# A change to a kernel

A Trainium2 kernel in Tile for eight cores. Each change is traced through the code before it is run; then its result is given, and at the end why.

## The inputs

From the reference program:

~~~python
D_MODEL = 1024
BATCH = 1
SEQ = 1024
DEPTH = 1
D_MIX = D_MODEL
NSA_HEADS = 8
NSA_KV_GROUPS = 2
NSA_HEAD_DIM = 64
NSA_HPG = NSA_HEADS // NSA_KV_GROUPS
CMP_BLOCK = 32
CMP_STRIDE = 16
CMP_HIDDEN = 256
SLC_BLOCK = 64
SLC_TOPK = 8
WINDOW = 512
FORCE_SCORE = 1e4
GLA_HEADS = 4
GLA_DK = 64
GLA_DV = 128
GLA_GATE_RANK = 16
GLA_TAU = 16.0
GLA_CHUNK = 64
ROPE_THETA = 500000.0
ROT_DIM = NSA_HEAD_DIM // 4
D_FF = 2816
CONV_W = 3
EPS = 1e-6
Q_BLOCK = 64
NEG = -1e30
NSA_Q_W = NSA_HEADS * NSA_HEAD_DIM
NSA_KV_W = NSA_KV_GROUPS * NSA_HEAD_DIM
GLA_QK_W = GLA_HEADS * GLA_DK
GLA_V_W = GLA_HEADS * GLA_DV
IN_SPLITS = [NSA_Q_W, 6 * NSA_KV_W, 3 * NSA_HEADS, GLA_QK_W, GLA_QK_W, GLA_V_W, GLA_GATE_RANK, GLA_V_W]
D_IN = sum(IN_SPLITS)
kernel_name = 'hymba_nsa_gla_convffn_block'
_drawn_inputs = setup_float32
def setup_float32(seed: int = 0) -> dict:
    key = jax.random.key(0)
    ks = jax.random.split(key, 24)
    L = DEPTH
    def nrm(k, shape, scale):
        return jax.random.normal(k, shape, jnp.float32) * scale
    def gain(k, shape):
        return 1.0 + 0.05 * jax.random.normal(k, shape, jnp.float32)
    cmp_in = CMP_BLOCK * NSA_HEAD_DIM
    return {
        'x': nrm(ks[0], (BATCH, SEQ, D_MODEL), 1.0),
        'attn_norm': gain(ks[1], (L, D_MODEL)),
        'w_in': nrm(ks[2], (L, D_MODEL, D_IN), D_MODEL ** -0.5),
        'nsa_q_norm': gain(ks[3], (L, NSA_HEAD_DIM)),
        'nsa_k_norm': gain(ks[4], (L, 3, NSA_HEAD_DIM)),
        'cmp_pos_k': nrm(ks[5], (L, CMP_BLOCK, NSA_HEAD_DIM), 0.1),
        'cmp_pos_v': nrm(ks[6], (L, CMP_BLOCK, NSA_HEAD_DIM), 0.1),
        'cmp_w1_k': nrm(ks[7], (L, cmp_in, CMP_HIDDEN), cmp_in ** -0.5),
        'cmp_w2_k': nrm(ks[8], (L, CMP_HIDDEN, NSA_HEAD_DIM), CMP_HIDDEN ** -0.5),
        'cmp_w1_v': nrm(ks[9], (L, cmp_in, CMP_HIDDEN), cmp_in ** -0.5),
        'cmp_w2_v': nrm(ks[10], (L, CMP_HIDDEN, NSA_HEAD_DIM), CMP_HIDDEN ** -0.5),
        'gla_w_gate2': nrm(ks[11], (L, GLA_GATE_RANK, GLA_QK_W), GLA_GATE_RANK ** -0.5),
        'gla_b_gate': nrm(ks[12], (L, GLA_QK_W), 0.1),
        'gla_out_norm': gain(ks[13], (L, GLA_DV)),
        'w_out': nrm(ks[14], (L, D_MIX, D_MODEL), D_MIX ** -0.5),
        'ffn_norm': gain(ks[15], (L, D_MODEL)),
        'w_up': nrm(ks[16], (L, D_MODEL, 2 * D_FF), D_MODEL ** -0.5),
        'conv_w': nrm(ks[17], (L, CONV_W, 2 * D_FF), CONV_W ** -0.5),
        'conv_b': nrm(ks[18], (L, 2 * D_FF), 0.02),
        'w_down': nrm(ks[19], (L, D_FF, D_MODEL), D_FF ** -0.5),
    }
def setup_float32(seed=0):
    import zlib
    import numpy as np
    out = dict(_drawn_inputs(seed))
    spreads = {}
    factors = {'nsa_q_norm': 8.0,
     'nsa_k_norm': 8.0,
     'cmp_pos_k': 8.0,
     'cmp_pos_v': 2.749,
     'gla_b_gate': 3.028,
     'conv_b': 4.15,
     'gla_out_norm': 2.921}
    for name, (base, spread) in spreads.items():
        noise = np.random.default_rng([zlib.crc32(name.encode()), seed]).standard_normal(out[name].shape)
        drawn = base * np.exp(spread * noise) if base else spread * noise
        out[name] = __import__('jax').numpy.asarray(drawn.astype(out[name].dtype))
    for name, factor in factors.items():
        out[name] = (out[name] * factor).astype(out[name].dtype)
    return out
def setup_inputs():
    return {k: jnp.asarray(v).astype(jnp.bfloat16) for k, v in setup_float32(0).items()}
~~~

## The kernel

This version passes the check below.

~~~python
import ml_dtypes
import numpy as np
import concourse.bass as bass
import concourse.tile as tile
from concourse import mybir
BF = mybir.dt.bfloat16
FP = mybir.dt.float32
HF = mybir.dt.float16
AF = mybir.ActivationFunctionType
ALU = mybir.AluOpType
AX = mybir.AxisListType
ALL = ("core_a", "core_b", "hbm")
RG = [list(range(8))]
NEG = -1e30
SELNEG = -60000.0
EPS = 1e-6
DFF = 2816
def input_shard_spec():
    return {
        "gla_w_gate2": (None, None, ("core_a", "core_b")),
        "gla_b_gate": (None, ("core_a", "core_b")),
        "gla_out_norm": (None, "hbm"),
    }
def _tables():
    t = np.arange(1024)
    inv = 500000.0 ** (-np.arange(8, dtype=np.float64) / 8)
    def rope(pos):
        ang = pos[:, None].astype(np.float32) * inv[None, :].astype(np.float32)
        c, s = np.cos(ang), np.sin(ang)
        return np.concatenate([c, c], 1), np.concatenate([-s, s], 1)
    c, s = rope(t)
    cs = np.stack([c, s], 1).reshape(8, 128, 2, 16).transpose(1, 0, 2, 3)
    cc, sc = rope(np.arange(64) * 16 + 31)
    csc = np.stack([cc, sc], 1)
    q = t.reshape(8, 128).T
    n = np.arange(64)
    mc = np.where((16 * n[None, None, :] + 31 <= q[:, :, None]) & (n < 63)[None, None, :], 0.0, NEG)
    valid = (q >= 31).astype(np.float32)
    j = np.arange(16)[None, None, :]
    cur = (q // 64)[:, :, None]
    forced = (j == 0) | (j == cur) | (j == cur - 1)
    causal = j * 64 <= q[:, :, None]
    m1 = np.where(causal & ~forced, 1.0, 0.0)
    m2 = np.where(causal, np.where(forced, 1e4, 0.0), -1.0)
    a = np.arange(128)
    le = a[None, :] <= a[:, None]
    md = np.where(le, 0.0, NEG)
    me = np.where(le, NEG, 0.0)
    masks = np.stack([md, me, md.T, me.T], 1)
    gm = ((a[:, None] // 64 == a[None, :] // 64) & (a[:, None] <= a[None, :])).astype(np.float32)
    ident = np.eye(128, dtype=np.float32)
    f32 = np.concatenate([cs.reshape(128, -1), valid], 1).astype(np.float32)
    b16 = np.concatenate([ident, masks.reshape(128, -1), gm, m1.reshape(128, -1), m2.reshape(128, -1), mc.reshape(128, -1)], 1)
    b16 = b16.astype(ml_dtypes.bfloat16)
    aug = np.zeros((18, 1024), np.float16)
    aug[:16] = (t[None, :] // 64 == np.arange(16)[:, None])
    aug[16:] = 1.0
    sel2 = np.zeros((8, 2, 130), ml_dtypes.bfloat16)
    sel2[1:, 0, 0] = 1.0
    sel2[1:, 1, 1] = 1.0
    return f32, b16, csc.astype(np.float32), aug, sel2
def kernel(tc: tile.TileContext, ins: dict, outs: list) -> None:
    nc = tc.nc
    pid = nc.partition_id()
    grp = pid // 4
    pair = pid // 2
    V, S, G, T = nc.vector, nc.scalar, nc.gpsimd, nc.tensor
    f32, b16, csc_np, aug_np, sel2_np = _tables()
    d_f32 = nc.inline_tensor(f32, name="tab_a")
    d_b16 = nc.inline_tensor(b16, name="tab_b")
    d_csc = nc.inline_tensor(csc_np.reshape(64, 32), name="tab_c")
    d_aug = nc.inline_tensor(aug_np, name="tab_d")
    d_sel2 = nc.inline_tensor(sel2_np, name="tab_e")
    win = ins["w_in"][0].rearrange("(k p) c -> p k c", p=128)
    wup_d = ins["w_up"][0].rearrange("(k p) c -> p k c", p=128)
    wdn_d = ins["w_down"][0].rearrange("(k p) c -> p k c", p=128)
    x_d = ins["x"][0]
    out_d = outs[0][0]
    NOSYNC = mybir.DependencyInfo(mybir.DependencyClass.NoSync, mybir.DependencyReason.DATA)
    SYNC = mybir.DependencyInfo(mybir.DependencyClass.Sync, mybir.DependencyReason.DATA)
    P0 = tc.sbuf_pool(name="p0", bufs=1)
    p0 = P0.__enter__()
    BG = tc.sbuf_pool(name="bigpool", bufs=1)
    bg = BG.__enter__()
    PS = tc.psum_pool(name="ps", bufs=2)
    ps = PS.__enter__()
    def bt(kb, shape, dt, name, bufs=1):
        return bg.tile(shape, dt, name=name, offset=int(kb * 1024), bufs=bufs)
    def psum_mm(name="mm"):
        return ps.tile([128, 512], FP, name=name, tag="mm")
    def psum_tp(dt, cols):
        return ps.tile([128, cols], dt, name="tp", tag="tp")
    def psum_big():
        return ps.tile([128, 1024], FP, name="big", tag="big")
    wout = p0.tile([128, 8, 1024], BF, name="wout")
    xo = p0.tile([128, 1024], BF, name="xo")
    xh = p0.tile([2, 1024], BF, name="xh")
    recv = p0.tile([128, 8, 130], BF, name="recv")
    identb = p0.tile([128, 128], BF, name="identb")
    identh = p0.tile([128, 128], HF, name="identh")
    onesb = p0.tile([128, 128], BF, name="onesb")
    sel2b = p0.tile([2, 130], BF, name="sel2b")
    cwT = p0.tile([128, 176], FP, name="cwT")
    gT = p0.tile([128, 17], FP, name="gT")
    epsb = p0.tile([128, 1], FP, name="epsb")
    nc.scalar.preload_act_table_set("natural_log_exp_and_others")
    w1 = bt(16, [128, 32, 256], BF, "w1")
    wnr = bt(32, [128, 8, 467], BF, "wnr")
    wtr = bt(39.5, [128, 8, 256], BF, "wtr")
    xT = [bt(48 + 8 * a, [128, 8, 512], HF, f"xT{a}") for a in range(2)]
    wn = bt(64, [128, 8, 467], HF, "wn")
    wt = bt(71.5, [128, 8, 256], HF, "wt")
    KK = bt(75.5, [128, 1056], BF, "KK")
    tabA = bt(95, [128, f32.shape[1]], FP, "tabA")
    mcmp = bt(101.5, [128, 512], BF, "mcmp")
    tabM = bt(108, [128, 896], BF, "tabM")
    small = p0.tile([16, 128], BF, name="small")
    def wload(dst, col, n):
        return dst, win[:, :, bass.ds(col, n)] if not isinstance(col, int) else win[:, :, col:col + n]
    nc.scalar.dma_start(out=identb[:], in_=d_b16[:, 0:128])
    nc.scalar.dma_start(out=small[0:8, :], in_=ins["attn_norm"][0].rearrange("(k p) -> k p", p=128))
    nc.scalar.dma_start(out=small[8:16, :], in_=ins["ffn_norm"][0].rearrange("(k p) -> k p", p=128))
    nc.sync.dma_start(out=xo[:], in_=x_d[bass.ds(pid * 128, 128), :])
    nc.sync.dma_start(*wload(wnr[:, :, 0:64], pid * 64, 64))
    nc.sync.dma_start(*wload(wtr[:, :, 0:64], grp * 64 + 512, 64))
    nc.sync.dma_start(*wload(wtr[:, :, 64:128], grp * 64 + 640, 64))
    gb = p0.tile([128, 4, 64], BF, name="gb")
    nc.scalar.dma_start(out=gb[:, 0, :], in_=ins["nsa_q_norm"][0].partition_broadcast(128))
    nc.scalar.dma_start(out=gb[:, 1:4, :], in_=ins["nsa_k_norm"][0].partition_broadcast(128))
    chain = []
    def bulk(out, in_):
        i = nc.sync.dma_start(out=out, in_=in_)
        if len(chain) >= 3:
            tc.add_manual_dep(i.ins, chain[-3].ins.name, SYNC, reason="bulk loads in flight")
        chain.append(i)
    w1k = ins["cmp_w1_k"][0].rearrange("(l d) h -> d l h", d=64)
    w1v = ins["cmp_w1_v"][0].rearrange("(l d) h -> d l h", d=64)
    nc.sync.dma_start(out=w1[0:64, 0:16], in_=w1k[:, 0:16])
    nc.sync.dma_start(out=w1[64:128, 0:16], in_=w1v[:, 0:16])
    pe = p0.tile([32, 128], BF, name="pe")
    nc.sync.dma_start(out=pe[:, 0:64], in_=ins["cmp_pos_k"][0])
    nc.sync.dma_start(out=pe[:, 64:128], in_=ins["cmp_pos_v"][0])
    nc.sync.dma_start(out=tabA[:], in_=d_f32[:])
    wup = [None] * 11
    wdn = [None] * 11
    def load_u(i):
        wup[i] = bt(8 * i, [128, 8, 2, 256], BF, f"wup{i}")
        for h in range(2):
            bulk(wup[i][:, :, h, :], wup_d[:, :, h * DFF + i * 256:h * DFF + (i + 1) * 256])
    def load_d(i):
        wdn[i] = bt(88 + 4 * i, [128, 2, 1024], BF, f"wdn{i}")
        bulk(wdn[i][:], wdn_d[:, 2 * i:2 * i + 2, :])
    V.tensor_copy(identh[:], identb[:])
    masks = tabM[:, 0:512].rearrange("p (a b) -> p a b", a=4)
    gmask = tabM[:, 512:640]
    sm1 = tabM[:, 640:768]
    sm2 = tabM[:, 768:896]
    cs = tabA[:, 0:256].rearrange("p (t a b) -> p t a b", t=8, a=2)
    valid = tabA[:, 256:264]
    G.memset(onesb[:], 1.0)
    V.memset(epsb[:], EPS)
    rst = bt(150, [128, 8, 64], BF, "rst")
    G.memset(rst[:], 1.0)
    G.memset(rst[:, :, 0:1], 0.0)
    bm = p0.tile([128, 8, 16], FP, name="bm")
    G.memset(bm[:], NEG)
    pt = psum_tp(BF, 1024)
    T.transpose(pt[:, 0:16], small[0:16, :], identb[0:16, 0:16])
    V.tensor_copy(gT[:, 0:16], pt[:, 0:16])
    def warm(n, after):
        pw = psum_tp(FP, 512)
        for _ in range(n):
            m = T.matmul(pw[:], lhsT=identb[:], rhs=xo[:, 0:512], start=True, stop=True)
            tc.add_manual_dep(m.ins, after.ins.name, NOSYNC, reason="keeps the array busy")
    def wscale(w, wr, a, b):
        for k in range(8):
            i = V.tensor_scalar(out=w[:, k, a:b], in0=wr[:, k, a:b], scalar1=gT[:, k:k + 1], scalar2=None, op0=ALU.mult)
        return i
    ssx = p0.tile([128, 2], FP, name="ssx")
    xn = bt(44, [128, 1024], HF, "xn")
    xs = bt(46, [128, 2, 512], HF, "xs")
    S.activation(out=xn[:], in_=xo[:], func=AF.Square, accum_out=ssx[:, 0:1])
    S.activation(out=ssx[:, 1:2], in_=ssx[:, 0:1], func=AF.Ln, scale=1.0 / 1024, bias=epsb[:])
    S.activation(out=ssx[:, 1:2], in_=ssx[:, 1:2], func=AF.Exp, scale=-0.5)
    with tc.collective(replica_groups=RG, shared_outs=[xT[0][:], xT[1][:]], sems=2) as cc:
        incs = []
        for a in range(2):
            V.tensor_scalar(out=xn[:, a * 512:(a + 1) * 512], in0=xo[:, a * 512:(a + 1) * 512], scalar1=ssx[:, 1:2], scalar2=None, op0=ALU.mult)
            pt = psum_tp(HF, 512)
            for k in range(4):
                tr = T.transpose(pt[:, k * 128:(k + 1) * 128], xn[:, (a * 4 + k) * 128:(a * 4 + k + 1) * 128], identh[:])
            xs_done = V.tensor_copy(xs[:, a, :], pt[:])
            incs.append(cc.remote_dma_broadcast_einops(xT[a][:], xs[:, a, :], remote_sem=cc.sems[a], repeat="R p f -> S p R f"))
        for a in range(2):
            cc.wait_inc(cc.sems[a], incs[a], acquire=[xT[a][:]])
    warm(11, tr)
    def xk(k, t0, t1):
        v = xT[k // 4][:, t0:t1, (k % 4) * 128:(k % 4 + 1) * 128]
        return v[:, 0, :] if t1 == t0 + 1 else v
    vaug = bt(126, [128, 8, 2, 65], BF, "vaug")
    misc = bt(128.25, [128, 8, 147], BF, "misc")
    G.memset(vaug[:, :, :, 64:65], 1.0)
    pq = psum_big()
    def proj_q(t):
        for k in range(8):
            T.matmul(pq[:, t * 64:(t + 1) * 64], lhsT=xk(k, t, t + 1), rhs=wn[:, k, 0:64], start=(k == 0), stop=(k == 7))
    zq = bt(78, [128, 8, 64], FP, "zq")
    sqq = bt(80, [128, 8, 64], FP, "sqq")
    zgk = bt(82, [128, 8, 128], FP, "zgk")
    sqk = bt(86, [128, 8, 128], FP, "sqk")
    znk = bt(90, [128, 8, 2, 64], HF, "znk")
    tq = bt(92, [128, 2, 8, 1, 16], FP, "tq")
    tk = bt(93, [128, 2, 8, 2, 16], FP, "tk")
    qaw = bt(122, [128, 8, 128], HF, "qaw")
    qas = bt(124, [128, 8, 128], HF, "qas")
    G.memset(qaw[:, :, 64:128], 0.0)
    G.memset(qas[:, :, 64:128], 0.0)
    ss3 = p0.tile([128, 24], FP, name="ss3")
    def norm_rope(r, sq, zg, zz, c1, c2, csl, na):
        n = 4 * na
        V.tensor_reduce(out=r, in_=sq, op=ALU.add, axis=AX.X)
        S.activation(out=r, in_=r, func=AF.Ln, scale=1.0 / 64, bias=epsb[:])
        S.activation(out=r, in_=r, func=AF.Exp, scale=-0.5)
        V.tensor_tensor(out=zz, in0=zg, in1=r.rearrange("p (t a) -> p t a", a=na).unsqueeze(3).to_broadcast([128, 4, na, 64]), op=ALU.mult)
        V.tensor_tensor(out=c1, in0=zz[:, :, :, 0:16], in1=csl[:, :, 0, :].unsqueeze(2).to_broadcast([128, 4, na, 16]), op=ALU.mult)
        V.tensor_tensor(out=c2[:, :, :, 0:8], in0=zz[:, :, :, 8:16], in1=csl[:, :, 1, 0:8].unsqueeze(2).to_broadcast([128, 4, na, 8]), op=ALU.mult)
        V.tensor_tensor(out=c2[:, :, :, 8:16], in0=zz[:, :, :, 0:8], in1=csl[:, :, 1, 8:16].unsqueeze(2).to_broadcast([128, 4, na, 8]), op=ALU.mult)
        return V.tensor_tensor(out=zz[:, :, :, 0:16], in0=c1, in1=c2, op=ALU.add)
    def qnorm(h):
        t0, t1 = 4 * h, 4 * h + 4
        pv = pq[:, t0 * 64:t1 * 64].rearrange("p (t d) -> p t d", t=4)
        S.activation(out=sqq[:, t0:t1, :], in_=pv, func=AF.Square)
        V.tensor_tensor(out=zq[:, t0:t1, :], in0=pv, in1=g32[:, 0, :].unsqueeze(1).to_broadcast([128, 4, 64]), op=ALU.mult)
        r = norm_rope(ss3[:, 4 * h:4 * h + 4], sqq[:, t0:t1, :], zq[:, t0:t1, :].unsqueeze(2), qaw[:, t0:t1, 0:64].unsqueeze(2),
                  tq[:, 0, t0:t1], tq[:, 1, t0:t1], cs[:, t0:t1], 1)
        G.tensor_copy(qas[:, t0:t1, 0:64], qaw[:, t0:t1, 0:64])
        return r
    def knorm(h):
        t0, t1 = 4 * h, 4 * h + 4
        norm_rope(ss3[:, 8 + 8 * h:16 + 8 * h], sqk[:, t0:t1, :].rearrange("p t (a d) -> p (t a) d", a=2),
                  zgk[:, t0:t1, :].rearrange("p t (a d) -> p t a d", a=2), znk[:, t0:t1],
                  tk[:, 0, t0:t1], tk[:, 1, t0:t1], cs[:, t0:t1], 2)
    def proj_N(t):
        pm = psum_mm()
        for k in range(8):
            T.matmul(pm[:, 0:403], lhsT=xk(k, t, t + 1), rhs=wn[:, k, 64:467], start=(k == 0), stop=(k == 7))
        S.activation(out=sqk[:, t, :], in_=pm[:, 0:128], func=AF.Square)
        V.tensor_tensor(out=zgk[:, t, :], in0=pm[:, 0:128], in1=g32[:, 2:4, :].rearrange("p a b -> p (a b)"), op=ALU.mult)
        S.copy(vaug[:, t, :, 0:64], pm[:, 128:256].rearrange("p (a b) -> p a b", a=2))
        S.copy(misc[:, t, :], pm[:, 256:403])
    wscale(wt, wtr, 0, 128)
    wq_done = wscale(wn, wnr, 0, 64)
    g32 = p0.tile([128, 4, 64], FP, name="g32")
    with tc.issue_after(wq_done.ins):
        V.tensor_copy(g32[:, 1:4, :], gb[:, 1:4, :])
        V.tensor_scalar(out=g32[:, 0, :], in0=gb[:, 0, :], scalar1=0.125, scalar2=None, op0=ALU.mult)
    for (a, b, src) in ((0, 64, w1k), (64, 128, w1v)):
        i = nc.sync.dma_start(out=w1[a:b, 16:32], in_=src[:, 16:32])
        tc.add_manual_dep(i.ins, wq_done.ins.name, SYNC, reason="behind the gather")
    bulk(*wload(wnr[:, :, 64:128], grp * 64 + 768, 64))
    bulk(*wload(wnr[:, :, 128:192], grp * 64 + 1024, 64))
    bulk(*wload(wnr[:, :, 192:256], grp * 64 + 896, 64))
    bulk(*wload(wnr[:, :, 256:320], grp * 64 + 1152, 64))
    bulk(*wload(wnr[:, :, 320:384], pid * 64 + 1816, 64))
    bulk(*wload(wnr[:, :, 384:448], pid * 64 + 2344, 64))
    bulk(*wload(wnr[:, :, 448:451], pid * 3 + 1280, 3))
    bulk(*wload(wnr[:, :, 451:467], 2328, 16))
    w2 = p0.tile([128, 2, 2, 64], BF, name="w2")
    nc.sync.dma_start(out=w2[:, 0], in_=ins["cmp_w2_k"][0].rearrange("(k p) c -> p k c", p=128))
    nc.sync.dma_start(out=w2[:, 1], in_=ins["cmp_w2_v"][0].rearrange("(k p) c -> p k c", p=128))
    csc = p0.tile([64, 2, 16], FP, name="csc")
    nc.sync.dma_start(out=csc[:], in_=d_csc[:].rearrange("p (a b) -> p a b", a=2))
    nc.sync.dma_start(out=mcmp[:], in_=d_b16[:, 1024:1536])
    bulk(*wload(wtr[:, :, 128:192], pair * 64 + 1304, 64))
    bulk(*wload(wtr[:, :, 192:256], pair * 64 + 1560, 64))
    nc.sync.dma_start(out=tabM[:], in_=d_b16[:, 128:1024])
    ksT = bt(114, [128, 1024], HF, "ksT")
    kwT = bt(116, [128, 1024], HF, "kwT")
    G.memset(ksT[64:128, :], 0.0)
    G.memset(kwT[64:128, :], 0.0)
    nc.sync.dma_start(out=ksT[64:81, :], in_=d_aug[0:17])
    nc.sync.dma_start(out=kwT[64:65, :], in_=d_aug[16:17])
    gob = p0.tile([128, 64], BF, name="gob")
    nc.sync.dma_start(out=gob[:], in_=ins["gla_out_norm"][0].partition_broadcast(128))
    wg2 = p0.tile([16, 64], BF, name="wg2")
    nc.sync.dma_start(out=wg2[:], in_=ins["gla_w_gate2"][0])
    bgr = p0.tile([1, 128], BF, name="bgr")
    nc.sync.dma_start(out=bgr[:, 0:64], in_=ins["gla_b_gate"][0:1, :])
    nc.sync.dma_start(out=bgr[:, 64:128], in_=ins["gla_b_gate"][0:1, :])
    nc.sync.dma_start(out=sel2b[:], in_=d_sel2[bass.ds(pid, 1)].rearrange("a b c -> (a b) c"))
    nc.sync.dma_start(out=xh[:], in_=x_d[bass.ds((pid * 128 + 1022) % 1024, 2), :])
    cwr = p0.tile([88, 2, 128], BF, name="cwr")
    cwd = ins["conv_w"][0].rearrange("j (c p) -> j c p", p=128)
    cbd = ins["conv_b"][0].rearrange("(c p) -> c p", p=128)
    nc.sync.dma_start(out=cwr[0:44, 0, :], in_=cwd[0])
    nc.sync.dma_start(out=cwr[44:88, 0, :], in_=cwd[1])
    nc.sync.dma_start(out=cwr[0:44, 1, :], in_=cwd[2])
    nc.sync.dma_start(out=cwr[44:88, 1, :], in_=cbd)
    pms = [psum_mm(), psum_mm()]
    for a in range(2):
        for h in range(2):
            for k in range(4 * a, 4 * a + 4):
                T.matmul(pms[h][:], lhsT=wt[:, k, 0:128], rhs=xk(k, 4 * h, 4 * h + 4), start=(k == 0), stop=(k == 7))
    S.copy(KK[:, 0:512], pms[0][:])
    S.copy(KK[:, 512:1024], pms[1][:])
    for t in range(8):
        proj_q(t)
    qnorm(0)
    qnorm(1)
    qT = bt(112, [128, 1024], HF, "qT")
    pt = psum_tp(BF, 1024)
    T.transpose(pt[:, 0:32], pe[:], identb[0:32, 0:32])
    S.copy(KK[:, 1024:1056], pt[:, 0:32])
    phs = [psum_big(), psum_big()]
    for l in range(32):
        for hid in range(2):
            for kv in range(2):
                T.matmul(phs[kv][:, hid * 512:hid * 512 + 65], lhsT=w1[kv * 64:kv * 64 + 64, l, hid * 128:(hid + 1) * 128],
                         rhs=KK[kv * 64:kv * 64 + 64, l:l + 1025:16], start=(l == 0), stop=(l == 31))
    pt = psum_tp(HF, 1024)
    for t in range(8):
        T.transpose(pt[:, t * 128:(t + 1) * 128], qaw[:, t, :], identh[:])
    V.tensor_copy(qT[:], pt[:])
    peb = p0.tile([128, 4], FP, name="peb")
    hid4 = p0.tile([128, 4, 64], BF, name="hid4")
    for kv in range(2):
        ph4 = phs[kv][:].rearrange("p (a b) -> p a b", a=2)
        q_done = V.tensor_copy(peb[:, kv * 2:kv * 2 + 2], ph4[:, :, 64])
        for a in range(2):
            ge = S.activation(out=hid4[:, kv * 2 + a, 0:63], in_=ph4[:, a, 0:63], func=AF.Gelu_apprx_tanh,
                              bias=peb[:, kv * 2 + a:kv * 2 + a + 1])
    with tc.issue_after(ge.ins):
        nc.scalar.preload_act_table_set("natural_log_exp_and_others")
    pc = psum_mm()
    for kv in range(2):
        for hid in range(2):
            T.matmul(pc[0:63, kv * 64:kv * 64 + 64], lhsT=hid4[:, kv * 2 + hid, 0:63], rhs=w2[:, kv, hid, :],
                     start=(hid == 0), stop=(hid == 1))
    kss = p0.tile([64, 2], FP, name="kss")
    ksc = p0.tile([64, 64], FP, name="ksc")
    S.activation(out=ksc[0:63, :], in_=pc[0:63, 0:64], func=AF.Square, accum_out=kss[0:63, 0:1])
    S.activation(out=kss[0:63, 1:2], in_=kss[0:63, 0:1], func=AF.Ln, scale=1.0 / 64, bias=epsb[0:63, :])
    S.activation(out=kss[0:63, 1:2], in_=kss[0:63, 1:2], func=AF.Exp, scale=-0.5)
    vc = p0.tile([64, 64], BF, name="vc")
    S.copy(vc[0:63, :], pc[0:63, 64:128])
    kz = p0.tile([64, 64], FP, name="kz")
    V.tensor_tensor(out=kz[0:63, :], in0=pc[0:63, 0:64], in1=g32[0:63, 1, :], op=ALU.mult)
    kn = p0.tile([64, 64], HF, name="kn")
    V.tensor_scalar(out=kn[0:63, :], in0=kz[0:63, :], scalar1=kss[0:63, 1:2], scalar2=None, op0=ALU.mult)
    k1 = p0.tile([64, 2, 16], FP, name="k1")
    V.tensor_tensor(out=k1[0:63, 0, :], in0=kn[0:63, 0:16], in1=csc[0:63, 0, :], op=ALU.mult)
    V.tensor_tensor(out=k1[0:63, 1, 0:8], in0=kn[0:63, 8:16], in1=csc[0:63, 1, 0:8], op=ALU.mult)
    V.tensor_tensor(out=k1[0:63, 1, 8:16], in0=kn[0:63, 0:8], in1=csc[0:63, 1, 8:16], op=ALU.mult)
    V.tensor_tensor(out=kn[0:63, 0:16], in0=k1[0:63, 0, :], in1=k1[0:63, 1, :], op=ALU.add)
    kcT = p0.tile([64, 64], HF, name="kcT")
    G.memset(kcT[:], 0.0)
    pt = psum_tp(HF, 1024)
    T.transpose(pt[0:64, 0:63], kn[0:63, :], identh[0:63, 0:63])
    V.tensor_copy(kcT[:, 0:63], pt[0:64, 0:63])
    pcs = psum_mm()
    T.matmul(pcs[:], lhsT=identb[:], rhs=mcmp[:], start=True, stop=False, skip_group_check=True)
    for t in range(8):
        T.matmul(pcs[:, t * 64:(t + 1) * 64], lhsT=qT[0:64, t * 128:(t + 1) * 128], rhs=kcT[:], start=False, stop=True, skip_group_check=True)
    sc = bt(96.5, [128, 8, 64], FP, "sc")
    cm = p0.tile([128, 8], FP, name="cm")
    cmn = p0.tile([128, 8], FP, name="cmn")
    csum = p0.tile([128, 8], FP, name="csum")
    V.tensor_reduce(out=cm[:], in_=pcs[:].rearrange("p (t n) -> p t n", t=8), op=ALU.max, axis=AX.X)
    V.tensor_scalar(out=cmn[:], in0=cm[:], scalar1=-1.0, scalar2=None, op0=ALU.mult)
    for t in range(8):
        S.activation(out=sc[:, t, :], in_=pcs[:, t * 64:(t + 1) * 64], func=AF.Exp, bias=cmn[:, t:t + 1], accum_out=csum[:, t:t + 1])
    cr = p0.tile([128, 8], FP, name="cr")
    V.reciprocal(out=cr[:], in_=csum[:])
    V.tensor_tensor(out=cr[:], in0=cr[:], in1=valid, op=ALU.mult)
    psl = p0.tile([128, 8, 16], FP, name="psl")
    V.tensor_reduce(out=psl[:].rearrange("p t j -> p (t j)"), in_=sc[:].rearrange("p t (j f) -> p (t j) f", f=4), op=ALU.add, axis=AX.X)
    V.tensor_tensor(out=psl[:, :, 1:16], in0=psl[:, :, 1:16], in1=sc[:, :, 3:63:4], op=ALU.add)
    V.tensor_tensor(out=psl[:], in0=psl[:], in1=cr[:].unsqueeze(2).to_broadcast([128, 8, 16]), op=ALU.mult)
    pslr = bt(132, [128, 8, 128], FP, "pslr")
    with tc.collective(replica_groups=RG, shared_outs=[pslr[:]], sems=1) as cc:
        (rs,) = cc.sems
        inc = cc.remote_dma_broadcast_einops(pslr[:], psl[:].rearrange("p t j -> p (t j)"), remote_sem=rs, repeat="R p f -> S p R f")
        cc.wait_inc(rs, inc, acquire=[pslr[:]])
    with tc.issue_after(q_done.ins):
        wscale(wn, wnr, 64, 467)
    for h in range(2):
        for t in range(4 * h, 4 * h + 4):
            proj_N(t)
        knorm(h)
    with tc.issue_after(q_done.ins):
        wscale(wt, wtr, 128, 256)
    load_d(4)
    for i in (0, 1):
        load_u(i)
    wod = ins["w_out"][0]
    bulk(wout[0:64], wod[0:512, :].rearrange("(r p) c -> p r c", p=64))
    bulk(wout[64:128], wod[512:1024, :].rearrange("(r p) c -> p r c", p=64))
    for i in (2, 3, 4, 5):
        load_u(i)
    gq2 = bt(159, [128, 512], FP, "gq2")
    gk2 = bt(161, [128, 512], FP, "gk2")
    for h in range(2):
        pm = psum_mm()
        for k in range(8):
            T.matmul(pm[:], lhsT=wt[:, k, 128:256], rhs=xk(k, 4 * h, 4 * h + 4), start=(k == 0), stop=(k == 7))
        S.copy(gq2[h * 64:h * 64 + 64, :], pm[0:64, :])
        S.copy(gk2[h * 64:h * 64 + 64, :], pm[64:128, :])
    pt = psum_tp(BF, 1024)
    for t in range(8):
        T.transpose(pt[0:16, t * 128:(t + 1) * 128], misc[:, t, 131:147], identb[:])
    glrT = bt(138, [16, 1024], BF, "glrT")
    S.copy(glrT[:], pt[0:16, :])
    bgT = p0.tile([128, 1], FP, name="bgT")
    pt = psum_tp(BF, 1024)
    T.transpose(pt[:, 0:1], bgr[:], identb[0:1, 0:1])
    V.tensor_copy(bgT[:], pt[:, 0:1])
    la = bt(163, [128, 512], FP, "la")
    lb = bt(165, [128, 512], FP, "lb")
    eb = bt(167, [128, 512], FP, "eb")
    pm = psum_mm()
    for h in range(2):
        T.matmul(pm[h * 64:h * 64 + 64, :], lhsT=wg2[:], rhs=glrT[:, h * 512:(h + 1) * 512], start=True, stop=True)
    S.activation(out=la[:], in_=pm[:], func=AF.Identity, bias=bgT[:])
    S.activation(out=lb[:], in_=la[:], func=AF.Abs)
    S.activation(out=lb[:], in_=lb[:], func=AF.Exp, scale=-1.0)
    S.activation(out=lb[:], in_=lb[:], func=AF.Ln, bias=1.0)
    V.scalar_tensor_tensor(out=la[:], in0=la[:], scalar=0.0, in1=lb[:], op0=ALU.min, op1=ALU.subtract)
    V.tensor_tensor_scan(out=lb[:], data0=rst[:].rearrange("p a b -> p (a b)"), data1=la[:], initial=0.0, op0=ALU.mult, op1=ALU.add)
    S.activation(out=eb[:], in_=lb[:], func=AF.Exp, scale=1.0 / 16)
    S.activation(out=la[:], in_=lb[:], func=AF.Exp, scale=-1.0 / 16)
    qtT = bt(169, [128, 512], BF, "qtT")
    ktT = bt(170, [128, 512], BF, "ktT")
    kdT = bt(171, [128, 512], BF, "kdT")
    dec = p0.tile([128, 8], FP, name="dec")
    V.tensor_tensor(out=ktT[:], in0=gk2[:], in1=la[:], op=ALU.mult)
    V.tensor_copy(dec[:], eb[:, 63::64])
    V.tensor_tensor(out=kdT[:].rearrange("p (c i) -> p c i", c=8), in0=ktT[:].rearrange("p (c i) -> p c i", c=8),
                    in1=dec[:].unsqueeze(2).to_broadcast([128, 8, 64]), op=ALU.mult)
    V.scalar_tensor_tensor(out=qtT[:], in0=gq2[:], scalar=0.125, in1=eb[:], op0=ALU.mult, op1=ALU.mult)
    for i in (6, 7, 8, 9, 10):
        load_u(i)
    for (src, dst, eng) in ((1, kwT, V), (0, ksT, S)):
        pt = psum_tp(HF, 1024)
        for t in range(8):
            T.transpose(pt[0:64, t * 128:(t + 1) * 128], znk[:, t, src, :], identh[:])
        if eng is V:
            V.tensor_copy(dst[0:64, :], pt[0:64, :])
        else:
            S.copy(dst[0:64, :], pt[0:64, :])
    nm = p0.tile([128, 8], FP, name="nm")
    def rowmax(kT, i, j0, edge):
        pm = psum_big()
        n = (i + 1 - j0) * 128
        for c0 in range(0, n, 512):
            c1 = min(n, c0 + 512)
            last = c1 == n
            e = edge and c0 == 0
            T.matmul(pm[:, c0:c1], lhsT=qT[:, i * 128:(i + 1) * 128], rhs=kT[:, j0 * 128 + c0:j0 * 128 + c1],
                     start=True, stop=not (last or e), skip_group_check=True)
            if e:
                T.matmul(pm[:, 0:128], lhsT=identb[:], rhs=masks[:, 1, :], start=False, stop=not last, skip_group_check=True)
            if last:
                T.matmul(pm[:, n - 128:n], lhsT=identb[:], rhs=masks[:, 0, :], start=False, stop=True, skip_group_check=True)
        return pm[:, 0:n]
    for i in range(8):
        r = rowmax(kwT, i, max(0, i - 4), i >= 4)
        V.tensor_reduce(out=nm[:, i:i + 1], in_=r, op=ALU.max, axis=AX.X)
    for i in range(8):
        r = rowmax(ksT, i, 0, False)
        V.tensor_reduce(out=bm[:, i, 0:2 * i + 2], in_=r.rearrange("p (b k) -> p b k", k=64), op=ALU.max, axis=AX.X)
    pt = psum_tp(BF, 1024)
    for tt in range(4):
        T.transpose(pt[:, tt * 128:(tt + 1) * 128], kdT[:, tt * 128:(tt + 1) * 128], identb[:])
    kdN = bt(140.5, [128, 4, 2, 64], BF, "kdN")
    V.tensor_copy(kdN[:], pt[:, 0:512].rearrange("p (t h d) -> p t h d", t=4, h=2))
    am = bt(172, [128, 8, 128], BF, "am")
    for h in range(2):
        pm = psum_mm()
        for tt in range(4):
            cols = slice(tt * 128, (tt + 1) * 128)
            T.matmul(pm[:, cols], lhsT=ktT[h * 64:h * 64 + 64, cols], rhs=qtT[h * 64:h * 64 + 64, cols], start=True, stop=True)
        V.tensor_tensor(out=am[:, h * 4:h * 4 + 4, :], in0=pm[:].rearrange("p (t i) -> p t i", t=4),
                        in1=gmask.unsqueeze(1).to_broadcast([128, 4, 128]), op=ALU.mult)
    pds = psum_big()
    for c in range(15):
        t, o, h = c // 2, (c % 2) * 64, c // 8
        T.matmul(pds[h * 64:h * 64 + 64, o * 8 + t * 64:o * 8 + t * 64 + 64], lhsT=kdN[o:o + 64, t % 4, h, :],
                 rhs=misc[o:o + 64, t, 0:64], start=True, stop=True)
    sst = bt(159, [128, 8, 64], FP, "sst")
    sstb = bt(161, [128, 8, 64], BF, "sstb")
    for c in range(15):
        t, o, h = c // 2, (c % 2) * 64, c // 8
        p = slice(h * 64, h * 64 + 64)
        d = pds[p, o * 8 + t * 64:o * 8 + t * 64 + 64]
        n = c + 1
        dst = sst[(n // 8) * 64:(n // 8) * 64 + 64, n % 8, :]
        if c == 0:
            V.tensor_copy(dst, d)
        else:
            V.scalar_tensor_tensor(out=dst, in0=sst[p, c % 8, :], scalar=dec[p, c % 8:c % 8 + 1], in1=d, op0=ALU.mult, op1=ALU.add)
        if c == 6:
            G.tensor_copy(sstb[0:64, 1:8, :], sst[0:64, 1:8, :])
    G.tensor_copy(sstb[64:128], sst[64:128])
    og = bt(163, [128, 8, 64], FP, "og")
    ogs = bt(165, [128, 8, 64], FP, "ogs")
    gss = p0.tile([128, 8], FP, name="gss")
    for h in range(2):
        pg = psum_mm()
        for tt in range(4):
            t = h * 4 + tt
            T.matmul(pg[:, tt * 64:(tt + 1) * 64], lhsT=am[:, t, :], rhs=misc[:, t, 0:64], start=True, stop=False, skip_group_check=True)
            for hh in range(2):
                c = 2 * t + hh
                if c > 0:
                    T.matmul(pg[hh * 64:hh * 64 + 64, tt * 64:(tt + 1) * 64], lhsT=qtT[h * 64:h * 64 + 64, tt * 128 + hh * 64:tt * 128 + hh * 64 + 64],
                             rhs=sstb[h * 64:h * 64 + 64, c % 8, :], start=False, stop=(hh == 1), skip_group_check=True)
        pv = pg[:, 0:256].rearrange("p (t d) -> p t d", t=4)
        S.copy(og[:, h * 4:h * 4 + 4, :], pv)
        S.activation(out=ogs[:, h * 4:h * 4 + 4, :], in_=pv, func=AF.Square)
    V.tensor_reduce(out=gss[:], in_=ogs[:], op=ALU.add, axis=AX.X)
    gssr = p0.tile([128, 8, 8], FP, name="gssr")
    with tc.collective(replica_groups=RG, shared_outs=[gssr[:]], sems=1) as cc:
        (rs,) = cc.sems
        inc = cc.remote_dma_broadcast_einops(gssr[:], gss[:], remote_sem=rs, repeat="R p f -> S p R f")
        cc.wait_inc(rs, inc, acquire=[gssr[:]])
    sg = bt(167, [128, 8, 64], FP, "sg")
    G.tensor_scalar(out=sg[:], in0=misc[:, :, 64:128], scalar1=-1.0, scalar2=80.0, op0=ALU.mult, op1=ALU.min)
    S.activation(out=sg[:], in_=sg[:], func=AF.Exp)
    S.activation(out=sg[:], in_=sg[:], func=AF.Ln, bias=1.0)
    S.activation(out=sg[:], in_=sg[:], func=AF.Exp, scale=-1.0)
    G.tensor_tensor(out=sg[:], in0=sg[:], in1=misc[:, :, 64:128], op=ALU.mult)
    G.tensor_tensor(out=sg[:], in0=sg[:], in1=gob[:].unsqueeze(1).to_broadcast([128, 8, 64]), op=ALU.mult)
    G.tensor_tensor(out=og[:], in0=og[:], in1=sg[:], op=ALU.mult)
    pb = bt(98.5, [128, 8, 64], BF, "pb")
    G.tensor_copy(pb[:], sc[:])
    pt = psum_tp(BF, 1024)
    for t in range(8):
        T.transpose(pt[0:64, t * 128:(t + 1) * 128], pb[:, t, :], identb[:])
    pTc = bt(99.5, [64, 1024], BF, "pTc")
    S.copy(pTc[:], pt[0:64, :])
    po = psum_mm()
    for t in range(8):
        T.matmul(po[:, t * 64:(t + 1) * 64], lhsT=pTc[0:63, t * 128:(t + 1) * 128], rhs=vc[0:63, :], start=True, stop=True)
    gt = p0.tile([128, 8, 3], FP, name="gt")
    V.tensor_scalar(out=gt[:], in0=misc[:, :, 128:131], scalar1=-1.0, scalar2=80.0, op0=ALU.mult, op1=ALU.min)
    S.activation(out=gt[:], in_=gt[:], func=AF.Exp)
    V.tensor_scalar(out=gt[:], in0=gt[:], scalar1=1.0, scalar2=None, op0=ALU.add)
    V.reciprocal(out=gt[:], in_=gt[:])
    V.tensor_tensor(out=cr[:], in0=cr[:], in1=gt[:, :, 0], op=ALU.mult)
    oacc = bt(136, [128, 8, 64], FP, "oacc")
    V.tensor_tensor(out=oacc[:], in0=po[:].rearrange("p (t d) -> p t d", t=8),
                    in1=cr[:].unsqueeze(2).to_broadcast([128, 8, 64]), op=ALU.mult)
    pt = psum_tp(BF, 1024)
    for a in range(2):
        T.transpose(pt[:, a * 88:(a + 1) * 88], cwr[:, a, :], identb[0:88, 0:88])
    S.copy(cwT[:], pt[:, 0:176])
    def retr(dst, src):
        pt = psum_tp(HF, 1024)
        for t in range(8):
            T.transpose(pt[:, t * 128:(t + 1) * 128], src[:, t, :], identh[:])
        V.tensor_copy(dst[:, 0:512], pt[:, 0:512])
        S.copy(dst[:, 512:1024], pt[:, 512:1024])
    def attend(kT, q2, pall, vi, window, finish):
        pts = []
        off = 0
        pos = {}
        def st(j):
            nonlocal off
            i1 = min(8, j + 5) if window else 8
            n = (i1 - j) * 128
            pm = psum_big()
            for c0 in range(0, n, 512):
                c1 = min(n, c0 + 512)
                first = c0 == 0
                edge = window and n == 640 and c1 == n
                T.matmul(pm[:, c0:c1], lhsT=kT[:, j * 128:(j + 1) * 128], rhs=q2[:, j * 128 + c0:j * 128 + c1],
                         start=True, stop=not (first or edge), skip_group_check=True)
                if first:
                    T.matmul(pm[:, 0:128], lhsT=identb[:], rhs=masks[:, 2, :], start=False, stop=not edge, skip_group_check=True)
                if edge:
                    T.matmul(pm[:, 512:640], lhsT=identb[:], rhs=masks[:, 3, :], start=False, stop=True, skip_group_check=True)
            pj = pall[:, off:off + n]
            off += n
            S.activation(out=pj, in_=pm[:, 0:n], func=AF.Exp)
            pts.append(pj)
        def av(i):
            g, ii = i // 4, i % 4
            if ii == 0:
                pos[g] = psum_mm()
            pm = pos[g]
            j0 = max(0, i - 4) if window else 0
            for j in range(j0, i + 1):
                T.matmul(pm[:, ii * 65:ii * 65 + 65], lhsT=pts[j][:, (i - j) * 128:(i - j + 1) * 128], rhs=vaug[:, j, vi, :],
                         start=(j == j0), stop=(j == i))
            if ii == 3:
                o4 = pm[:, 0:260].rearrange("p (a b) -> p a b", a=4)
                cf = p0.tile([128, 4], FP, name=f"cf{vi}{g}")
                V.reciprocal(out=cf[:], in_=o4[:, :, 64])
                V.tensor_tensor(out=cf[:], in0=cf[:], in1=gt[:, 4 * g:4 * g + 4, vi + 1], op=ALU.mult)
                for a in range(4):
                    finish(4 * g + a, o4[:, a, 0:64], cf[:, a:a + 1])
        for j in range(8):
            st(j)
            if j > 0:
                av(j - 1)
        av(7)
    for i in (0, 1, 2, 3):
        load_d(i)
    score = p0.tile([128, 8, 16], FP, name="score")
    sc2 = score[:].rearrange("p t j -> p (t j)")
    V.tensor_reduce(out=sc2, in_=pslr[:, bass.ds(grp * 4, 4), :].rearrange("p r f -> p f r"), op=ALU.add, axis=AX.X)
    V.tensor_tensor(out=sc2, in0=sc2, in1=sm1, op=ALU.mult)
    V.tensor_tensor(out=sc2, in0=sc2, in1=sm2, op=ALU.add)
    mx8 = p0.tile([128, 8, 8], FP, name="mx8")
    rep = p0.tile([128, 8, 16], FP, name="rep")
    for t in range(8):
        V.max(out=mx8[:, t, :], in_=score[:, t, :])
        V.match_replace(out=rep[:, t, :], in_to_replace=mx8[:, t, :], in_values=score[:, t, :], imm_value=-5.0)
    V.tensor_scalar(out=qas[:, :, 64:80], in0=rep[:], scalar1=-5.0, scalar2=SELNEG, op0=ALU.not_equal, op1=ALU.mult)
    V.tensor_tensor(out=bm[:], in0=bm[:], in1=qas[:, :, 64:80], op=ALU.add)
    nms = p0.tile([128, 8], FP, name="nms")
    V.tensor_reduce(out=nms[:], in_=bm[:], op=ALU.max, axis=AX.X)
    V.tensor_scalar(out=qas[:, :, 80], in0=nms[:], scalar1=-1.0, scalar2=None, op0=ALU.mult)
    q2s = bt(120, [128, 1024], HF, "q2s")
    retr(q2s, qas)
    V.tensor_scalar(out=qaw[:, :, 64], in0=nm[:], scalar1=-1.0, scalar2=None, op0=ALU.mult)
    q2w = bt(118, [128, 1024], HF, "q2w")
    retr(q2w, qaw)
    oN = bt(138, [128, 8, 128], BF, "oN")
    pallw = bt(142.5, [128, 3840], BF, "pallw")
    def fin_w(i, o, c):
        V.scalar_tensor_tensor(out=oacc[:, i, :], in0=o, scalar=c, in1=oacc[:, i, :], op0=ALU.mult, op1=ALU.add)
    attend(kwT, q2w, pallw, 1, True, fin_w)
    palls = bt(150, [128, 4608], BF, "palls")
    def fin_s(i, o, c):
        V.scalar_tensor_tensor(out=oN[:, i, 0:64], in0=o, scalar=c, in1=oacc[:, i, :], op0=ALU.mult, op1=ALU.add)
    attend(ksT, q2s, palls, 0, False, fin_s)
    gr = p0.tile([128, 8], FP, name="gr")
    V.tensor_reduce(out=gr[:], in_=gssr[:, bass.ds(pair * 2, 2), :].rearrange("p r t -> p t r"), op=ALU.add, axis=AX.X)
    S.activation(out=gr[:], in_=gr[:], func=AF.Ln, scale=1.0 / 128, bias=epsb[:])
    S.activation(out=gr[:], in_=gr[:], func=AF.Exp, scale=-0.5)
    V.tensor_tensor(out=oN[:, :, 64:128], in0=og[:], in1=gr[:].unsqueeze(2).to_broadcast([128, 8, 64]), op=ALU.mult)
    send = bt(140, [128, 8, 130], BF, "send")
    G.memset(send[:, 0, 0:2], 0.0)
    for h in range(2):
        pt = psum_tp(BF, 512)
        for tt in range(4):
            last_tr = T.transpose(pt[:, tt * 128:(tt + 1) * 128], oN[:, h * 4 + tt, :], identb[:])
        p4 = pt[:].rearrange("p (t c) -> p t c", t=4)
        V.tensor_copy(send[:, h * 4:h * 4 + 4, 2:130], p4)
        n = 4 if h == 0 else 3
        S.copy(send[:, h * 4 + 1:h * 4 + 1 + n, 0:2], p4[:, 0:n, 126:128])
    with tc.collective(replica_groups=RG, shared_outs=[recv[:]], sems=1) as cc:
        (rs,) = cc.sems
        inc = cc.remote_dma_broadcast_einops(recv[:], send[:], remote_sem=rs, rearrange="R p S f -> S p R f")
        cc.wait_inc(rs, inc, acquire=[recv[:]])
    for i in (5, 6, 7, 8, 9, 10):
        load_d(i)
    hT = bt(132, [128, 8, 130], BF, "hT")
    hs = bt(134.25, [128, 8, 130], BF, "hs")
    hg = bt(151, [128, 8, 130], BF, "hg")
    hn = bt(136.5, [128, 8, 130], BF, "hn")
    rb = bt(138.75, [128, 130], FP, "rb")
    act = bt(139.5, [128, 22, 128], BF, "act")
    groups = [(0, 3), (3, 6), (6, 8)]
    bigp = psum_big()
    hp = [bigp[:, 0:390], bigp[:, 512:902], psum_mm()[:, 0:260]]
    for gi, (a, b) in enumerate(groups):
        for k in range(a, b):
            o = hp[gi][:, (k - a) * 130:(k - a + 1) * 130]
            m = T.matmul(o, lhsT=xh[:, k * 128:(k + 1) * 128], rhs=sel2b[:], start=(k == a), stop=False, skip_group_check=True)
            tc.add_manual_dep(m.ins, last_tr.ins.name, NOSYNC, reason="behind the exchange's input")
            T.matmul(o[:, 2:130], lhsT=xo[:, k * 128:(k + 1) * 128], rhs=identb[:], start=False, stop=False, skip_group_check=True)
    for gi, (a, b) in enumerate(groups):
        for k in range(a, b):
            o = hp[gi][:, (k - a) * 130:(k - a + 1) * 130]
            for r in range(8):
                T.matmul(o, lhsT=wout[:, r, k * 128:(k + 1) * 128], rhs=recv[:, r, :], start=False, stop=(r == 7), skip_group_check=True)
        pv = hp[gi].rearrange("p (k c) -> p k c", c=130)
        V.tensor_copy(hT[:, a:b, :], pv)
        S.activation(out=hs[:, a:b, :], in_=pv, func=AF.Square)
        for k in range(a, b):
            S.activation(out=hg[:, k, :], in_=pv[:, k - a, :], func=AF.Identity, scale=gT[:, 8 + k:9 + k])
    pss = psum_mm()
    for k in range(8):
        T.matmul(pss[:, 0:130], lhsT=onesb[:], rhs=hs[:, k, :], start=(k == 0), stop=(k == 7))
    S.activation(out=rb[:], in_=pss[:, 0:130], func=AF.Ln, scale=1.0 / 1024, bias=epsb[:])
    re = S.activation(out=rb[:], in_=rb[:], func=AF.Exp, scale=-0.5)
    with tc.issue_after(re.ins):
        nc.scalar.preload_act_table_set("silu_and_others")
    V.tensor_tensor(out=hn[:, 0:4, :], in0=hg[:, 0:4, :], in1=rb[:].unsqueeze(1).to_broadcast([128, 4, 130]), op=ALU.mult)
    V.tensor_tensor(out=hn[:, 4:8, :], in0=hg[:, 4:8, :], in1=rb[:].unsqueeze(1).to_broadcast([128, 4, 130]), op=ALU.mult)
    PS.__exit__(None, None, None)
    PF = tc.psum_pool(name="psf", bufs=1, reuse_waits="tile")
    pf = PF.__enter__()
    pd = [pf.tile([128, 512], FP, name=f"pd{n}") for n in range(2)]
    yt = [bt(145.25 + 0.5 * i, [128, 128], FP, f"yt{i}") for i in range(6)]
    y2t = [bt(148.25 + 0.25 * i, [128, 128], BF, f"y2t{i}") for i in range(6)]
    slt = [bt(149.75 + 0.25 * i, [128, 128], BF, f"slt{i}") for i in range(3)]
    for c in range(22):
        pu = pf.tile([128, 2, 130], FP, name="pu", tag="pu", bufs=5)
        for h in range(2):
            for k in range(8):
                T.matmul(pu[:, h, :], lhsT=wup[c // 2][:, k, h, (c % 2) * 128:(c % 2) * 128 + 128], rhs=hn[:, k, :], start=(k == 0), stop=(k == 7))
            ct = h * 22 + c
            y = yt[(2 * c + h) % 6]
            S.activation(out=y[:], in_=pu[:, h, 2:130], func=AF.Identity, scale=cwT[:, 88 + ct:89 + ct], bias=cwT[:, 132 + ct:133 + ct])
            V.scalar_tensor_tensor(out=y[:], in0=pu[:, h, 1:129], scalar=cwT[:, 44 + ct:45 + ct], in1=y[:], op0=ALU.mult, op1=ALU.add)
            V.scalar_tensor_tensor(out=y2t[(2 * c + h) % 6][:], in0=pu[:, h, 0:128], scalar=cwT[:, ct:ct + 1], in1=y[:], op0=ALU.mult, op1=ALU.add)
        sl = slt[c % 3]
        S.activation(out=sl[:], in_=y2t[(2 * c) % 6][:], func=AF.Silu)
        G.tensor_tensor(out=act[:, c, :], in0=sl[:], in1=y2t[(2 * c + 1) % 6][:], op=ALU.mult)
    ob = bt(170, [128, 4, 256], BF, "ob")
    every = [bt(154 + 4 * n, [128, 8, 256], BF, f"every{n}") for n in range(4)]
    with tc.collective(replica_groups=RG, shared_outs=[e[:] for e in every], sems=4) as cc:
        incs = []
        def store(n):
            cc.wait_inc(cc.sems[n], incs[n], acquire=[every[n][:]])
            nc.sync.dma_start(out=out_d[:, n * 256:(n + 1) * 256].rearrange("(r p) f -> p r f", p=128), in_=every[n][:])
        for n in range(4):
            o = pd[n // 2][:, (n % 2) * 256:(n % 2) * 256 + 256]
            for k in range(2):
                T.matmul(o[:, k * 128:(k + 1) * 128], lhsT=hT[:, 2 * n + k, 2:130], rhs=identb[:], start=(n % 2 == 0 and k == 0), stop=False, skip_group_check=True)
            for c in range(22):
                T.matmul(o, lhsT=act[:, c, :], rhs=wdn[c // 2][:, c % 2, n * 256:(n + 1) * 256], start=False, stop=(c == 21), skip_group_check=True)
            V.tensor_copy(ob[:, n, :], o)
            incs.append(cc.remote_dma_broadcast_einops(every[n][:], ob[:, n, :], remote_sem=cc.sems[n], repeat="R p f -> S p R f"))
            if n > 0:
                store(n - 1)
        store(3)
    PF.__exit__(None, None, None)
    BG.__exit__(None, None, None)
    P0.__exit__(None, None, None)
~~~

## The check

Each version is built for the chip and then run in the instruction-level simulator with its race detector on. The run must end, and the outputs must be finite and agree with the reference within bounds. A version can fail by a data race, a semaphore race, a deadlock, NaN or inf, wrong values, a read of memory that it has not written, or a refusal by the build. The simulator fills memory that was never written with NaN and refuses most reads of bytes that still belong to an earlier tile. Tile gives a tile its slot at its first write; tiles of one tag take their slots in the order in which the code first writes them, while other ready work may be reordered; a deadlock over slots is found when the kernel is built.

## Change 1, to the kernel above

~~~diff
--- before.py
+++ after.py
@@ -3,6 +3,8 @@
 import concourse.bass as bass
 import concourse.tile as tile
 from concourse import mybir
+from concourse.kernels.custom_comms.operand import get_peer_info
+from concourse.libnrt import PhysicalAddress, logical_to_physical_core_id
 BF = mybir.dt.bfloat16
 FP = mybir.dt.float32
 HF = mybir.dt.float16
@@ -697,7 +699,9 @@
     yt = [bt(145.25 + 0.5 * i, [128, 128], FP, f"yt{i}") for i in range(6)]
     y2t = [bt(148.25 + 0.25 * i, [128, 128], BF, f"y2t{i}") for i in range(6)]
     slt = [bt(149.75 + 0.25 * i, [128, 128], BF, f"slt{i}") for i in range(3)]
-    for c in range(22):
+    ob = bt(170, [128, 4, 256], BF, "ob")
+    every = [bt(154 + 4 * n, [128, 7, 256], BF, f"every{n}") for n in range(4)]
+    def up(c):
         pu = pf.tile([128, 2, 130], FP, name="pu", tag="pu", bufs=5)
         for h in range(2):
             for k in range(8):
@@ -710,24 +714,56 @@
         sl = slt[c % 3]
         S.activation(out=sl[:], in_=y2t[(2 * c) % 6][:], func=AF.Silu)
         G.tensor_tensor(out=act[:, c, :], in0=sl[:], in1=y2t[(2 * c + 1) % 6][:], op=ALU.mult)
-    ob = bt(170, [128, 4, 256], BF, "ob")
-    every = [bt(154 + 4 * n, [128, 8, 256], BF, f"every{n}") for n in range(4)]
+    def residual(a, b):
+        for k in range(a, b):
+            T.matmul(pd[k // 4][:, (k % 4) * 128:(k % 4 + 1) * 128], lhsT=hT[:, k, 2:130], rhs=identb[:], start=(k % 4 == 0), stop=False, skip_group_check=True)
+    def down(c, n0, n1):
+        T.matmul(pd[n0 // 2][:, (n0 % 2) * 256:(n0 % 2) * 256 + (n1 - n0) * 256], lhsT=act[:, c, :], rhs=wdn[c // 2][:, c % 2, n0 * 256:n1 * 256],
+                 start=False, stop=(c == 21), skip_group_check=True)
+    def evict(n):
+        V.tensor_copy(ob[:, n, 0:128], pd[n // 2][:, (n % 2) * 256:(n % 2) * 256 + 128])
+        S.copy(ob[:, n, 128:256], pd[n // 2][:, (n % 2) * 256 + 128:(n % 2) * 256 + 256])
+    LAG = 4
+    with tc.manual_schedule(engines={mybir.EngineType.PE}):
+        residual(0, 4)
+        for c in range(22):
+            up(c)
+            if c >= LAG:
+                down(c - LAG, 0, 2)
+        residual(4, 8)
+        for c in range(14):
+            down(c, 2, 3)
+        for c in range(22 - LAG, 22):
+            down(c, 0, 2)
+        evict(0)
+        evict(1)
+        for c in range(14, 22):
+            down(c, 2, 3)
+        evict(2)
+        for c in range(22):
+            down(c, 3, 4)
+        evict(3)
     with tc.collective(replica_groups=RG, shared_outs=[e[:] for e in every], sems=4) as cc:
-        incs = []
-        def store(n):
-            cc.wait_inc(cc.sems[n], incs[n], acquire=[every[n][:]])
-            nc.sync.dma_start(out=out_d[:, n * 256:(n + 1) * 256].rearrange("(r p) f -> p r f", p=128), in_=every[n][:])
-        for n in range(4):
-            o = pd[n // 2][:, (n % 2) * 256:(n % 2) * 256 + 256]
-            for k in range(2):
-                T.matmul(o[:, k * 128:(k + 1) * 128], lhsT=hT[:, 2 * n + k, 2:130], rhs=identb[:], start=(n % 2 == 0 and k == 0), stop=False, skip_group_check=True)
-            for c in range(22):
-                T.matmul(o, lhsT=act[:, c, :], rhs=wdn[c // 2][:, c % 2, n * 256:(n + 1) * 256], start=False, stop=(c == 21), skip_group_check=True)
-            V.tensor_copy(ob[:, n, :], o)
-            incs.append(cc.remote_dma_broadcast_einops(every[n][:], ob[:, n, :], remote_sem=cc.sems[n], repeat="R p f -> S p R f"))
-            if n > 0:
-                store(n - 1)
-        store(3)
+        for arm in tc.SwitchCoreId([mybir.EngineType.Pool], n=128):
+            r = arm.logical % 8
+            root = arm.logical - r
+            if r:
+                dst = PhysicalAddress.from_phys(logical_to_physical_core_id(root, arm.node_id_4), node_id=arm.node_id_4)
+                peer = get_peer_info(arm.pa, dst)
+                for n in range(4):
+                    cc.remote_dma(every[n][:, r - 1, :], ob[:, n, :], remote_sem=cc.sems[n], pid=peer.peer_pid, routing_id=peer.peer_routing_id, dma_engine_mask=peer.peer_dma_mask)
+            else:
+                cc.wait_entry_barrier(synchronizes=[])
+                me = arm.pa
+                for n in range(4):
+                    inc = 0
+                    for q in range(1, 8):
+                        src = PhysicalAddress.from_phys(logical_to_physical_core_id(root + q, arm.node_id_4), node_id=arm.node_id_4)
+                        inc += bin(get_peer_info(src, me).peer_dma_mask).count("1")
+                    cc.wait_inc(cc.sems[n], inc, acquire=[every[n][:]])
+    for n in range(4):
+        nc.sync.dma_start(out=out_d[0:128, n * 256:(n + 1) * 256], in_=ob[:, n, :])
+        nc.sync.dma_start(out=out_d[128:1024, n * 256:(n + 1) * 256].rearrange("(r p) f -> p r f", p=128), in_=every[n][:])
     PF.__exit__(None, None, None)
     BG.__exit__(None, None, None)
     P0.__exit__(None, None, None)
~~~

### Trace

1. The hunks in order.
- Imports: `get_peer_info`, `PhysicalAddress`, `logical_to_physical_core_id`.
- Up loop: it becomes `up(c)`. `ob` and `every` move above it, and `every[n]` shrinks from `[128, 8, 256]` to `[128, 7, 256]`.
- Down projection: it becomes `residual`, `down` and `evict` over `pd[0]` and `pd[1]`, interleaved with `LAG = 4` under a PE manual schedule. `evict` splits the PSUM copy between VectorE and ScalarE.
- Exchange: the broadcast to all cores becomes seven senders to one root, inside `tc.SwitchCoreId` on Pool, using `cc.sems[0..3]`.
- Store: two DMAs per `n`, one from `ob` and one from `every[n]`, placed after the switch and outside every arm.

2. Do the accumulation flags survive the reorder? `residual(0, 4)` runs k=0 with `start=True` on `pd[0]` columns 0:128, then k=1,2,3 with `start=False` on the other three blocks. The Trainium skill states that the first flagged matmul clears the bits of the whole 2 KiB bank, and that an unflagged one overwrites where the bit is clear. So the four blocks are overwritten and all 512 columns end with set bits. `down(c, 0, 2)` then adds 512 columns, which is exactly one bank. `residual(4, 8)` does the same to `pd[1]` with k=4. No second start reaches either bank, because each `pu` tile has its own bank. The sums are kept.

3. Is each `c` added once?
- Columns of `pd[0]`: at c=4 the loop runs `down(0, 0, 2)`, at c=12 `down(8, 0, 2)`, at c=21 `down(17, 0, 2)`. Then `range(18, 22)` adds 18 to 21.
- n=2: 0 to 13, then 14 to 21.
- n=3: 0 to 21.
Each is 22 terms, and `stop=(c == 21)` falls on the last of each. `wdn[c // 2][:, c % 2, n0 * 256:n1 * 256]` takes 512 columns for `0, 2` and 256 for the others, which match the outputs.

4. Can the fixed PE order block itself? `up(5)` is the sixth `pu` with `bufs=5`, so it needs the readers of `pu` 0. Those are ScalarE and VectorE operations that depend only on `up(0)`. `down(0, 0, 2)` comes after `up(4)` and needs `act[:, 0, :]`, whose chain ends in the GpSimd multiply of c=0. At c=21, `down(17, 0, 2)` needs `act` 17, already traced. Every edge points backward in the traced order, so there is no cycle. PSUM use is 2 banks for `pd` plus 5 for `pu`, 7 of 8.

5. Does `evict` collide? VectorE reads `pd[0]` columns 0:128 and ScalarE reads 128:256, in one bank. The skill warns that even two reads from different engines in one bank and quadrant raise an error. Both go through one tensor, and Tile's bank-level tracking serializes two engines on one bank of a tensor. `evict(2)` on `pd[1]` precedes `down(0, 3, 4)`, which writes the same bank, and the same tracking orders that pair. Closed by the common tile `pd[n // 2]`.

6. Are the new spaces sound? `every[n]` is 7·256·2 = 3584 bytes at 154, 158, 162 and 166 KiB, ending at 169.5 KiB. `ob` is 2048 bytes at 170 to 172. `act` ends at 145 and `slt` at 150.5. None of these overlap.

7. Does the root's wait count match? On the root the loop sums the set bits of seven `peer_dma_mask` values. Each sender r=1..7 sends once per `n` with the mask `get_peer_info(arm.pa, dst)` returns, from the same pair of addresses. The wait is for the full total on `cc.sems[n]`, with one semaphore per `n`, so no subset of senders can meet it. What `wait_entry_barrier(synchronizes=[])` orders inside the builder is not printed. The printed root does call it before waiting, and the senders use the collective's own `remote_dma`.

8. Does the root's output land in the right rows? Sender r writes `every[n][:, r - 1, :]`, and slice r-1 is stored to rows 128 + (r-1)·128 = 128r. Row block 0 comes from the root's own `ob`. For r=7 the rows are 896 to 1023. The root's output is complete.

9. What does a non-root core read? For r=1, the arm executes four `cc.remote_dma` calls whose destination is the root's `every`. No core sends to r=1, since every `dst` is built from `root`. That arm holds no `wait_inc` and no local write to `every`. After the switch every core still runs
`nc.sync.dma_start(out=out_d[128:1024, ...], in_=every[n][:])`.
So on seven cores the source tile has no writer under that name. In the removed code, `remote_dma_broadcast_einops` filled `every[n]` on every core, and `cc.wait_inc` followed on every core before its store.

10. What lies in those bytes? `every0` at 154 to 157.5 KiB covers part of `palls` (150 to 159). `every1` covers the end of `palls`, `sst` and part of `sstb`. `every2` covers `sstb`, `gk2` remains, `og` and the start of `ogs`. `every3` covers `ogs`, `sg` and `qtT`. These are earlier tiles' data. Could `shared_outs` count as a write? It names the tiles as receivers for the scheduler; it puts no data in them on a core that nobody addresses. The read is thus of another tile's bytes, and the simulator refuses most such reads.

11. Could the stray store be harmless? Only if non-root outputs are disregarded and the simulator lets the read through. The lines that pick the compared output are not printed. The read itself happens on every schedule.

12. Ranking. Flags, banks, counts and rows close. The one open fault is the store of `every[n]` on cores with r from 1 to 7, certain on every schedule. The forecast is a refusal at that read; wrong rows on those cores would come only after it. The remaining uncertainty is whether such cores' reads and outputs are examined.

Verdict before the run: it reads memory that it has not written, or goes out of bounds (chance of passing: 36 in 100).

### Result

The version read memory that it had not written, or went out of bounds.

~~~text
concourse.bass_interp.WorkerFailure: Worker process crashed during simulation: 2 (exit code 1), 7 (exit code 1)
Worker 2 raised RuntimeError: Attempt to read data for sbuf tensor every0_1473 (id: 158) accessed memory that's potentially conflicting with
- palls_1209 (line 90, id: 125)
(The other workers' errors are in this exception's `raised`, and on stderr.)
~~~

## Trying a fix

Steps 9 and 10 found this fault. Worker 2 has r = 1, so nothing fills its `every0` (id 158, from 154 KiB). The unconditional store reads it while the bytes still count as those of `palls` (id 125, 150 to 159 KiB). Worker 7 crashed too; its message is cut.

~~~diff
--- before.py
+++ after.py
@@ -762,7 +762,7 @@
                         inc += bin(get_peer_info(src, me).peer_dma_mask).count("1")
                     cc.wait_inc(cc.sems[n], inc, acquire=[every[n][:]])
+                    nc.gpsimd.dma_start(out=out_d[128:1024, n * 256:(n + 1) * 256].rearrange("(r p) f -> p r f", p=128), in_=every[n][:])
     for n in range(4):
         nc.sync.dma_start(out=out_d[0:128, n * 256:(n + 1) * 256], in_=ob[:, n, :])
-        nc.sync.dma_start(out=out_d[128:1024, n * 256:(n + 1) * 256].rearrange("(r p) f -> p r f", p=128), in_=every[n][:])
     PF.__exit__(None, None, None)
     BG.__exit__(None, None, None)
~~~

Only the root now reads `every[n]`, in the arm that announces its count, so the read waits for all seven senders. The store moves to the Pool queue because the switch names only Pool. Non-root cores leave rows 128 to 1023 unwritten; if their outputs are compared, the run fails with wrong values or NaN. That is the main risk, followed by the entry barrier with `synchronizes=[]` and the DMA inside an arm. Chance of passing: 60 in 100.

The patched version passed the check.

The run confirms, in the simulator, that the root's own reads of `every[n]` are sound behind the counts in its arm; the patched version was not run on a chip. The patch cures the fault: no core reads `every[n]` without senders. It gives up the SP queue for that store. The store of `ob` stays outside the arms, so each non-root core still writes its own block to rows 0 to 127, harmless only if unused.

## Why change 1 failed

The deciding rule is about writers: a dependent after the join waits for the largest count over the arms, and the join pads the other arms up to it, so a core that nobody addresses is released there without data. The simulator refuses most reads of bytes that still belong to an earlier tile. Before the change, the broadcast filled `every[n]` on all eight cores.

On a chip. The failing store would put stale bytes in rows that likely nobody uses, while the root's rows come from real sends; likely only the checker objects.

The trace in hindsight. The forecast was right. Step 9 decided it, finding no writer of `every` on the seven other cores, and step 10 gave the right earlier tile under `every0`. One detail in step 10 is false: "`every2` covers `sstb`". `sstb` is 1024 bytes at 161 KiB and ends at 162, where `every2` starts. Step 7's entry barrier rested on unprinted builder behaviour. The result settles step 11's second condition: the simulator does refuse the read. The patched version passes although its non-root cores never write rows 128 to 1023, so those rows are likely not compared, which step 11 left open.

To carry over. When an all-core broadcast becomes a gather to one root, check every later read of the receive buffer that stays outside the arms: each core that executes it needs a local or remote writer of those bytes.
